# A change to a kernel

A Trainium2 kernel in raw Bass. Each change is traced through the code before it is run; then its result is given, and at the end why.

## The inputs

From the reference program:

~~~python
D_MODEL = 1024
BATCH = 1
SEQ = 256
DEPTH = 1
SSD_INNER = 2 * D_MODEL
SSD_HEAD_DIM = 64
SSD_HEADS = SSD_INNER // SSD_HEAD_DIM
SSD_GROUPS = 8
SSD_HEADS_PER_GROUP = SSD_HEADS // SSD_GROUPS
SSD_STATE = 128
SSD_CONV = 4
SSD_CHUNK = 128
SSD_CONV_DIM = SSD_INNER + 2 * SSD_GROUPS * SSD_STATE
SC_WIDTH = D_MODEL
SC_KERNEL = 3
N_EXPERTS = 64
TOP_K = 8
N_EXPERT_GROUPS = 8
TOPK_EXPERT_GROUPS = 4
D_EXPERT = 256
ROUTED_SCALE = 2.5
MOE_BLOCK = 128
LN_EPS = 1e-5
RMS_EPS = 1e-5
ALPHA = (2.0 * DEPTH) ** 0.25
BETA = (8.0 * DEPTH) ** -0.25
_IN_SIZES = (SSD_INNER, SSD_CONV_DIM, SSD_HEADS, SC_WIDTH, SC_WIDTH, SC_WIDTH, D_MODEL, D_MODEL)
IN_COLS = int(sum(_IN_SIZES))
IN_SPLITS = [int(v) for v in np.cumsum(_IN_SIZES)[:-1]]
DEPTH_2 = 2
HEAD_DIM = 64
FOX_HEADS = 8
FOX_WIDTH = FOX_HEADS * HEAD_DIM
POOL_GROUPS = 4
POOL_WINDOWS = (2, 4, 8, 16)
POOL_WIDTH = D_MODEL - FOX_WIDTH
POOL_GROUP_DIM = POOL_WIDTH // POOL_GROUPS
Q_BLOCK = 128
DECAY_LORA = 64
def setup_inputs(seed=0):
    out = dict(first_inputs(seed))
    for name, value in second_inputs(seed + 1).items():
        if name != "x":
            out[name + "_2"] = value
    return out
def setup_inputs(seed=0):
    import zlib
    import numpy as np
    out = dict(_drawn_inputs(seed))
    spreads = {}
    factors = {'ssd_conv_b': 8.0,
     'ssd_D': 7.569,
     'ssd_norm_w': 2.861,
     'hy_q_gain_2': 4.024,
     'hy_k_gain_2': 4.089,
     'rw_k_k_2': 6.462,
     'rw_ln_b_2': 6.932}
    for name, (base, spread) in spreads.items():
        noise = np.random.default_rng([zlib.crc32(name.encode()), seed]).standard_normal(out[name].shape)
        drawn = base * np.exp(spread * noise) if base else spread * noise
        out[name] = __import__('jax').numpy.asarray(drawn.astype(out[name].dtype))
    for name, factor in factors.items():
        out[name] = (out[name] * factor).astype(out[name].dtype)
    return out
~~~

## The kernel

This version passes the check below. Parts that the changes do not touch are left out, as marked.

~~~python
from contextlib import ExitStack
import concourse.bass as bass
from concourse import mybir
F32 = mybir.dt.float32
F32R = mybir.dt.float32r
I32 = mybir.dt.int32
ALU = mybir.AluOpType
ACT = mybir.ActivationFunctionType
AX_X = mybir.AxisListType.X
P = 128
T = 256
NT = T // P
D = 1024
# ... lines 14 to 21 left out
EXPERTS = 64
# ... lines 23 to 30 left out
CH = 64
# ... lines 32 to 36 left out
SLOTS = 6
TW = 2048
BANKS = 8
R_BUFS = (3, 14)
TILE_STAGES = [("ada1", 8), ("z", 8), ("xbc", 16), ("sc", 12), ("gates", 8), ("sc_out", 4), ("gate1a", 2), ("gate1b", 2),
               ("ssd_out", 8),
               ("w_o", 4), ("ada2", 8), ("gate2a", 2), ("moe", 3), ("gate2b", 2), ("hy_in", 10), ("hy_out", 4),
               ("ffn0", 3 * (D_FF // F_E)), ("rw_r", 4), ("rw_k", 4), ("rw_v", 4), ("rw_o", 4),
               ("ffn1", 3 * (D_FF // F_E))]
UNIT_STAGES = [("ada1", 8), ("h1T", 4), ("z", 8), ("dt", 3), ("xbc", 32), ("sc", 24), ("dec", 2), ("gates", 16), ("xsT", 8),
               ("BT", 2), ("ssd", 64), ("gate1a", 2), ("sc_out", 8), ("gate1b", 2), ("yT", 8), ("ssd_out", 8), ("w_o", 4),
               ("ada2", 8), ("gate2a", 2), ("h2T", 4), ("router", 3), ("gate2b", 2), ("moe", 0), ("a0T", 4), ("f", 3), ("hy_in", 10), ("qkT", 4),
# ... lines 49 to 63 left out
TILES = starts(TILE_STAGES)
UNITS = starts(UNIT_STAGES)
N_TILES = TILES["end"]
EXPERTS_BEFORE = {"moe": 0, "ffn0": 1, "ffn1": 1 + D_FF // F_E}
EXPERTS_OF = {"moe": 1, "ffn0": D_FF // F_E, "ffn1": D_FF // F_E}
SPLIT = ("z", "xbc", "sc", "gates", "ssd_out", "sc_out", "w_o", "moe", "hy_in", "hy_out", "ffn0", "rw_r", "rw_k", "rw_v", "rw_o", "ffn1")
ADA_ROWS = {"ada1": 0, "gate1a": 8, "gate1b": 10, "ada2": 12, "gate2a": 20, "gate2b": 22}
NEXT = {"ffn0": "rw_r"}
FIRST_STEP = starts([("solo", 8), ("mixed", 16), ("narrow", 12)])
FIRST_UNIT = starts([("solo", 8), ("pair", 16), ("quad", 40), ("over", 40)])
STEPS, W_UNITS, OVER = FIRST_STEP["end"], FIRST_UNIT["end"], FIRST_UNIT["end"] - EXPERTS
# ... lines 75 to 81 stand in the diff
def sets_of(i):
    n = ORDER[:i].count(ORDER[i])
    pair, quad, over = (FIRST_UNIT[name] for name in ("pair", "quad", "over"))
    mixed, narrow = FIRST_STEP["narrow"] - FIRST_STEP["mixed"], STEPS - FIRST_STEP["narrow"]
    return {"solo": [n], "mixed": [pair + n, quad + n, over + n],
            "narrow": [quad + mixed + 2 * n, quad + mixed + 2 * n + 1, over + mixed + narrow + n, over + mixed + n]}[ORDER[i]]
def groups_of(i):
    cuts = {"solo": [(0, 0, P)], "mixed": [(0, 0, 32), (0, 32, 64), (1, 64, 96), (2, 96, P)],
            "narrow": [(h, GROUP * h, GROUP * h + GROUP) for h in range(4)]}[ORDER[i]]
    return [(first_of(i) + h, slice(at, end)) for h, at, end in cuts]
FIRSTS = [sum(len(sets_of(n)) for n in range(i)) for i in range(STEPS)]
def first_of(i):
    return FIRSTS[i]
# ... lines 95 to 104 stand in the diff
    order = [("x", 0, 0), ("x", 0, 1)]
    for i in range(STEPS):
        order.append(("gu", i, 0))
# ... lines 108 to 116 left out
def mu(kind, i, n=0):
    return MOE[kind, i, n]
# ... lines 119 to 175 left out
ROUTE = starts([("iota", P), ("row", 16), ("part", 1), ("base", EXPERTS)])
ROWS = P * STEPS
OVER_COL = STEPS - FIRST_STEP["mixed"]
# ... lines 179 to 186 left out
def build(nc, a, out, dbg=None):
    with ExitStack() as ctx:
        ring_at = (nc.sbuf_base + 31) // 32 * 32
        ring = ctx.enter_context(nc.sbuf_tensor("ring", [P, SLOTS, TW], F32))
        ring_lo = nc.alloc_sbuf_tensor_at("ring_lo", [P, SLOTS, TW], F32R, offset=ring_at)
        arena_at = (nc.sbuf_base + 31) // 32 * 32
        arena = ctx.enter_context(nc.sbuf_tensor("arena", [P, 16 * TW], F32))
        arena_r = nc.alloc_sbuf_tensor_at("arena_r", [P, (R_BUFS[1] - R_BUFS[0]) * TW], F32R,
                                          offset=arena_at + R_BUFS[0] * TW * 4)
        last_r = nc.alloc_sbuf_tensor_at("last_r", [P, 2, TW], F32R, offset=arena_at + 14 * TW * 4)
# ... lines 197 to 206 left out
        def sem(name):
            if name not in sems:
                sems[name] = ctx.enter_context(nc.semaphore(name))
            return sems[name]
# ... lines 211 to 249 left out
        def full(eng, stage, i):
            eng.wait_ge(sem(f"ps_full{bank(stage, i)}"), use(stage, i) + 1)
# ... lines 252 to 266 left out
        def loaded(pe, stage, i, rounds=0):
            pe.wait_ge(sem(f"w_loaded{slot(stage, i)}"), ((TILES[stage] + i) // SLOTS + 1 + rounds) * 16)
        def used(mm, stage, i):
            mm.then_inc(sem(f"w_used{slot(stage, i)}"), 1)
        def splits(stage, i, rounds=0):
            s, n = slot(stage, i), i // SLOTS + 1
            for name, width in TILE_STAGES:
                if name == stage:
                    break
                if name in SPLIT:
                    n += sum((TILES[name] + m) % SLOTS == s for m in range(width))
# ... lines 278 to 289 left out
        for s in range(SLOTS):
            sem(f"w_loaded{s}")
            sem(f"w_used{s}")
# ... lines 293 to 311 left out
        b14, b15 = buf(14), buf(15)
        ssdp = b15[:, 0:456]
        rows1 = b15[:, 456:616]
        router_w = b15[:, 616:1128].rearrange("p (k e) -> p k e", e=EXPERTS)
# ... lines 316 to 325 left out
        cb_masked = b15[:, 1128:1384].rearrange("p (s n) -> p s n", s=2)
        y_part = b15[:, 1384:1896].rearrange("p (s n) -> p s n", s=2)
# ... lines 328 to 343 left out
        def routing(name, n):
            return b15[:, 1128 + route_small[name]:1128 + route_small[name] + n]
        key, expert_rows = pairs_of(routing("key", 16)), routing("rows", 192)
        key_gate, pair_no, slot_no = routing("key_gate", 16), routing("pair_no", 16), routing("slot_no", 16)
        key_int, pair_int = routing("key_int", 16).bitcast(I32), routing("pair_int", 16).bitcast(I32)
# ... lines 349 to 360 left out
        route = buf(1)[:, D + 256:D + 256 + ROUTE["end"]]
        table = buf(1)[:, D + 512:2 * D]
# ... lines 363 to 374 stand in the diff
        y_high, y_low = (w.rearrange("p (s n) -> p s n", s=2) for w in (rbuf(3), last_r[:, 1, :]))
        places_of = last_r[:, 0, 1536:2048].rearrange("p (s n) -> p s n", s=2)
        tok_at = table[:, 3 * STEPS + W_UNITS:5 * STEPS + W_UNITS].rearrange("p (t n) -> p t n", t=NT)
# ... lines 378 to 393 left out
        def hi_of(stage, i):
            return w_hi[slot(stage, i)] if stage in ("ffn0", "ffn1") else high3[(TILES[stage] + i) % 3]
# ... lines 396 to 406 left out
        pool_w = b15[:, 256:768].rearrange("p (g n) -> p g n", g=4)
        rows2 = b15[:, 64:200]
# ... lines 409 to 414 left out
        g2a, g2b = b14[:, D:2 * D], b15[0:32, D:2 * D]
# ... lines 416 to 423 left out
        mq = [b.rearrange("p (h s n) -> p h s n", h=8, s=4) for b in (b15, twin[:, 0:TW], spare[:, 1, :], buf(13))]
# ... lines 425 to 440 left out
        def _(sp):
            def tile(n):
                if n >= SLOTS:
                    sp.wait_ge(sem(f"w_used{n % SLOTS}"), n // SLOTS)
                sp.dma_start(ring[:, n % SLOTS, :], a["weights"][n]).then_inc(sem(f"w_loaded{n % SLOTS}"), 16)
            after_moe = TILES["hy_in"]
            for n in range(after_moe):
                tile(n)
            def after_rows(n):
                w = [w for w, s in ring_sets.items() if n % SLOTS in (s, s + 1, s + 2)][0]
                if n % SLOTS == ring_sets[w] + 2:
                    full(sp, "moe", mu("y", last_step(w), 1))
# ... lines 453 to 458 stand in the diff
                tile(n)
            sp.wait_ge(sem("acc_read"), 8)
            sp.dma_start(out[0].rearrange("(t p) n -> p t n", p=P), x).then_inc(sem("out_stored"), 16)
            sp.wait_ge(sem("out_stored"), 16)
            if dbg:
                for i, (name, ap) in enumerate(dbg):
                    src = {"arena": arena[:], "small": small[:]}[name]
                    sp.dma_start(ap, src).then_inc(sem("dbg"), 16)
                    sp.wait_ge(sem("dbg"), 16 * (i + 1))
        @block.gpsimd
        def _(pool):
            def row(dst, src):
                return pool.dma_start(dst, src.to_broadcast([P, src.shape[1]]))
            pool.dma_start(sml("c", 24), a["c"]).then_inc(sem("c_in"), 16)
            pool_step = Steps(pool, "pool_order")
            pool.dma_start(x, a["x"][0].rearrange("(t p) n -> p t n", p=P)).then_inc(sem("x_in"), 16)
# ... lines 475 to 477 left out
            pool.dma_start(b15[:, 616:1128], a["router_w"]).then_inc(sem("params1_in"), 16)
            row(rows1, a["rows1"]).then_inc(sem("params1_in"), 16)
# ... lines 480 to 487 left out
            rest_of_tiles("z", TILES["sc_out"] + 2 - TILES["z"], TILES["xbc"] - TILES["z"])
# ... lines 489 to 526 left out
            row(buf(7), a["ln1"]).then_inc(sem("ln_in"), 16)
            def gather(i):
                if i >= 3:
                    full(pool, "moe", mu("x", i - 3, 1))
                pool.indirect_dma_start(x_rows[i % 3], None, h2_rows,
                                        bass.IndirectOffsetOnAxis(ap=x_at[:, row_of(i):row_of(i) + 1], axis=0),
# ... lines 533 to 582 stand in the diff
            pool.wait_ge(sem("combined"), STEPS)
            pool.dma_start(b15[:, 768:1024], a["f_w"]).then_inc(sem("hy_params_in"), 16)
            row(b15[:, 64:200], a["rows2"]).then_inc(sem("hy_params_in"), 16)
            pool.dma_start(b15[:, 256:768], a["pool_w"]).then_inc(sem("hy_params_in"), 16)
            pool.dma_start(b14, a["bands"]).then_inc(sem("hy_params_in"), 16)
            all_read(pool, "hy_out", 4)
            pool.dma_start(buf(0, 2)[:, 0:KC * 288], a["lora1"]).then_inc(sem("lora_in"), 16)
# ... lines 590 to 596 stand in the diff
            row(buf(6)[:, 0:D], a["rw_kk_ka"][:, D:2 * D]).then_inc(sem("ka_rk_in"), 16)
            row(buf(7)[:, 0:D], a["rw_rk"]).then_inc(sem("ka_rk_in"), 16)
# ... lines 599 to 605 left out
            row(buf(12), a["rw_ln"]).then_inc(sem("rw_ln_in"), 16)
# ... lines 607 to 619 left out
        def _(pe):
# ... lines 621 to 625 left out
            def used_late(stage, i):
                late.append(f"w_used{slot(stage, i)}")
# ... lines 628 to 635 left out
            def product_tok(stage, lhs, unit, tile, ready=None, quarter_ready=None, by_quarter=None):
                for t in range(NT):
                    claim(pe, stage, unit + t)
                for half in range(2):
# ... lines 640 to 643 left out
                    for t in range(NT):
                        for k in range(4 * half, 4 * half + 4):
# ... lines 646 to 649 left out
                            head, mm = three(pb(stage, unit + t), [part[:, k, tokens(t)] for part in lhs], stage,
# ... lines 651 to 728 left out
            def experts(stage):
                before, count = EXPERTS_BEFORE[stage], EXPERTS_OF[stage]
                def gate_up(e, j, rounds, t, warm, turned=None):
                    if warm:
                        pe.wait_ge(sem(f"hid{t}"), before + e)
                    for k in range(KC):
                        if turned and k % 2 == 0:
                            was_read(pe, turned, k // 2)
                        tile = gate_up_tile(j, k // 4)
                        if t == 0 and k % 4 == 0:
                            split(stage, tile, rounds)
                        head, mm = three(ps[:, 5 - t, :], (hT_hi[:, k, tokens(t)], hT_lo[:, k, tokens(t)]),
                                         stage, tile, slice((k % 4) * 512, (k % 4 + 1) * 512), k == 0, k == KC - 1)
                        if k == 0:
                            carry(head)
                        if t == NT - 1 and k == 3:
                            used(mm, stage, tile)
                    mm.then_inc(sem(f"gu_full{t}"), 1)
                    if t == NT - 1:
                        used_late(stage, tile)
# ... lines 749 to 757 left out
                def down(e, tile, rounds, t, first, last):
                    pe.wait_ge(sem(f"hidT{t}"), before + e + 1)
                    if t == 0:
                        split(stage, tile, rounds)
                    for f in range(2):
                        for half in range(2):
                            fs = slice(f * P, (f + 1) * P)
                            head, mm = three(ps[:, 2 * t + half, :], (hidT_hi[:, t, fs], hidT_lo[:, t, fs]), stage, tile,
                                             slice(f * D + half * 512, f * D + half * 512 + 512),
                                             first and f == 0, last and f == 1)
                            if f == 0 and half == 0:
                                carry(head)
                    mm.then_inc(sem(f"down_done{t}"), 1)
                    if t == NT - 1:
                        used_late(stage, tile)
                def step(e, j, rounds=0, first=False, second=False):
                    warm = not first or before > 0
                    gate_up(e, j, rounds, 0, warm, turned=first and TURNED[stage])
                    if not first:
                        turn_hidden(e - 1, 1, warm)
                        down(e - 1, down_tile(j - 1), rounds, 0, second, False)
                    gate_up(e, j, rounds, 1, warm)
                    turn_hidden(e, 0, warm)
                    if not first:
                        down(e - 1, down_tile(j - 1), rounds, 1, second, False)
# ... lines 783 to 790 left out
                if stage == "moe":
# ... lines 792 to 804 left out
                    down(0, 2, 0, 0, True, True)
                    row_table()
                    banks_read((4, 5))
                    down(0, 2, 0, 1, True, True)
# ... lines 809 to 817 left out
                down(count - 1, down_tile(count - 1, True), 0, 0, False, True)
                down(count - 1, down_tile(count - 1, True), 0, 1, False, True)
# ... lines 820 to 867 left out
            def row_table():
                for half in range(2):
                    pe.wait_ge(sem("marks"), 5 + half)
                    mm = slot_table(row_sums, row_mark, range(8 * half, 8 * half + 8))
# ... lines 872 to 878 stand in the diff
                        claim(pe, "moe", mu("x", i, b))
                        for k in range(4):
                            mm = pe.transpose(pb("moe", mu("x", i, b))[:, k * P:(k + 1) * P],
                                              x_rows[i % 3][:, (4 * b + k) * P:(4 * b + k + 1) * P], ident)
                            if k == 0:
                                carry(mm)
# ... lines 885 to 909 stand in the diff
                            for h, (s, at) in enumerate(groups_of(i)):
                                mm = pe.matmul(pb("moe", mu("y", i, n))[at, :], hid_cols[:, i % 2, f, at],
                                               dn_w[s % SETS][:, f * D + n * 512:f * D + n * 512 + 512],
                                               start=(f == 0), stop=(f == 1), skip_group_check=True)
                                if n == f == h == 0:
                                    carry(mm)
                        filled(mm, "moe", mu("y", i, n))
                def combine(i):
# ... lines 918 to 920 left out
                    for t in range(NT):
                        for n in range(2):
                            for part in (y_high, y_low):
                                mm = pe.matmul(ps[:, 2 * t + n, :], places_of[:, i % 2, tokens(t)],
                                               part[:, i % 2, n * 512:(n + 1) * 512], start=False,
# ... lines 926 to 930 left out
                pe.wait_ge(sem("tables"), 3)
                for i in range(STEPS):
                    gate_up(i)
                    if i:
                        down(i - 1)
# ... lines 936 to 940 left out
                down(STEPS - 1)
                combine(STEPS - 2)
                combine(STEPS - 1)
            def partial(stage, u):
                claim(pe, stage, 2 * u)
                dst = pb(stage, 2 * u)
                for k in range(KC):
# ... lines 948 to 955 left out
                    if k == 3:
                        used(mm, stage, 2 * u)
                        for half in range(0 if stage == "ada1" else 2):
                            pe.wait_ge(sem("b_ada_in"), 16)
                            r = ADA_ROWS[stage] + 2 * u + half
                            pe.matmul(dst[32 * half:32 * half + 32, 256 * half:256 * half + 256],
                                      ident[0:24, r:r + 1].to_broadcast([24, 32]), ada_bias, start=False, stop=False,
# ... lines 963 to 1101 left out
            stack("f", b15[:, 768:1024].rearrange("p (k m) -> p k m", m=HEADS), HEADS, (hT_hi, hT_lo), rounded="a0_lo")
            for u in range(5):
                product_tok("hy_in", (hT_hi, hT_lo), 2 * u, 2 * u)
# ... lines 1105 to 1177 left out
                            quarter_ready=lambda q: pe.wait_ge(sem("variant_lo"), q + 1))
            for n, stage in ((1, "rw_k"), (2, "rw_v")):
# ... lines 1180 to 1186 stand in the diff
            small_product("la", 0, pb("la", 0)[64:128, 0:T], [(lora1[:, k, 64:128], variant[0][:, k, :]) for k in range(KC)])
# ... lines 1188 to 1194 stand in the diff
            for i in range(4):
                cols, t = slice(i // 2 * 512, i // 2 * 512 + 512), i % 2
                small_product("w2", i, pb("w2", i), [(lora_wa[0:64, tokens(t)], lora2[0:64, cols])])
# ... lines 1198 to 1204 stand in the diff
                                                     (lora_g2[:, tokens(t)], g2b[:, cols])])
            pe.wait_ge(sem("logw"), 1)
# ... lines 1207 to 1397 left out
        def _(act):
# ... lines 1399 to 1413 left out
            def round_tile(stage, i, rounds=0, turn=False):
                loaded(act, stage, i, rounds)
                s = slot(stage, i)
                if turn or (stage not in ("ffn0", "ffn1", "moe") and i >= 3):
                    act.wait_ge(sem(f"w_used{slot(stage, i - 3)}"), (TILES[stage] + i - 3) // SLOTS + 1)
# ... lines 1419 to 1505 left out
            def routed():
# ... lines 1507 to 1520 left out
                for i in range(STEPS):
# ... lines 1522 to 1524 left out
                    fn(sg_s[:, i % 2, :], pb("moe", mu("gu", i))[:, 0:F_E], ACT.Silu).then_inc(sem("sg_s"), 1)
# ... lines 1526 to 1534 left out
                round_tile("hy_in", 0)
                y_rounded(STEPS - 1)
                round_tile("hy_in", 1)
# ... lines 1538 to 1678 left out
            round_tiles("moe", 0, 1)
# ... lines 1680 to 1684 left out
            round_tile("moe", 2)
# ... lines 1686 to 1698 left out
            round_tile("hy_in", 2)
            stacked_sums("f")
            for t in range(NT):
                round_tile("hy_in", 3 + t)
                root_of_squares(t)
            hy = [q_tok, k_tok, v_tok, og, u_tok]
            for i in range(10):
# ... lines 1706 to 1710 left out
                    round_tile("hy_in", 7)
                    root(32)
                    round_tile("hy_in", 8)
                elif i % 2 == 0 and i:
                    round_ahead("hy_in", i // 2, 10)
                if i == 8:
                    act.wait_ge(sem(f"w_used{slot('hy_in', 7)}"), (TILES["hy_in"] + 7) // SLOTS + 1)
                    round_tile("hy_out", 0)
                    act.wait_ge(sem(f"w_used{slot('hy_in', 8)}"), (TILES["hy_in"] + 8) // SLOTS + 1)
# ... lines 1720 to 1879 left out
        def _(dve):
            step = Steps(dve, "dve_order")
            ts, tt, stt = dve.tensor_scalar, dve.tensor_tensor, dve.scalar_tensor_tensor
            M, A, S = ALU.mult, ALU.add, ALU.subtract
# ... lines 1884 to 1939 left out
            def modulation(stage):
                for u in range(4):
                    part = h_tok[:, :, u // 2 * 512:(u // 2 + 1) * 512]
                    full(dve, stage, 2 * u + 1)
                    mod = rows(pb(stage, 2 * u + 1), NT)
                    if u % 2 == 0:
                        step.read(stt(out=part, in0=mod, scalar=1.0, in1=part, op0=A, op1=M), stage, 2 * u + 1)
                    else:
                        step.read(tt(part, mod, part, A), stage, 2 * u + 1)
# ... lines 1949 to 1952 left out
            def rest_of_tile(stage, i, rounds=0):
                s = slot(stage, i)
                dve.wait_ge(sem(f"w_hi{s}"), splits(stage, i, rounds))
                tt(ring_lo[:, s, :], ring[:, s, :], hi_of(stage, i).bitcast(F32), S).then_inc(sem(f"w_split{s}"), 1)
# ... lines 1957 to 1964 left out
            def hT_parts(stage, gain=None, lo=13):
                for i in range(4):
# ... lines 1967 to 1969 left out
                    for c in range(chunks):
                        if gain is None:
                            at = slice(i * 512, (i + 1) * 512)
                            step.read(tt(rbuf(lo)[:, at], pb(stage, i), rbuf(4)[:, at].bitcast(F32), S), stage, i)
                        else:
                            j = 2 * i + c
                            ins = stt(out=hT_lo[:, j, :], in0=pb(stage, i)[:, c * T:(c + 1) * T],
                                      scalar=gain[:, j:j + 1], in1=hT_hi[:, j, :].bitcast(F32), op0=M, op1=S)
# ... lines 1978 to 1987 left out
            def placed(weigh):
# ... lines 1989 to 1992 left out
                part = route[:, ROUTE["part"]:ROUTE["part"] + 1]
# ... lines 1994 to 2001 left out
                step(tt(number, number, part[0:EXPERTS, :], A))
# ... lines 2003 to 2006 left out
                step(tt(excess, cnt, cap, S))
                step(ts(excess, excess, 1.0 / GROUP, None, M))
                step(ts(steps_over, numbers[:, 0:8], excess, None, ALU.is_lt))
# ... lines 2010 to 2016 stand in the diff
                weigh()
                dve.wait_ge(sem("slots"), 3)
                step(ts(owned, numbers[:, 0:OVER], upto_col, None, ALU.is_ge))
                step(tt(moved, upto_col, extra, S))
                step(ts(moved, moved, float(GROUP), float(ROWS), M, A))
                step(tt(moved, moved, cap, S))
                step(tt(moved, moved, base, S))
# ... lines 2024 to 2026 left out
                step(dve.tensor_copy(expert_rows, expert_sums))
                step(stt(out=w_at[:, EXPERTS:W_UNITS], in0=owner_sums, scalar=float(P),
                         in1=part.to_broadcast([P, OVER]), op0=M, op1=A), "tables")
                base_row, cap_row, moved_row = (rows(expert_rows[:, EXPERTS * v:EXPERTS * (v + 1)], NT) for v in range(3))
# ... lines 2031 to 2037 left out
            def experts(stage):
# ... lines 2039 to 2043 left out
                def hidden(e, t):
                    dve.wait_ge(sem(f"hidT_hi{t}"), before + e + 1)
                    tt(hidT_lo[:, t, :], ps[:, 6 + t, 0:T], hidT_hi[:, t, :].bitcast(F32), S).then_inc(sem(f"hidT{t}"), 1)
# ... lines 2047 to 2077 left out
            dve.wait_ge(sem("x_in"), 16)
# ... lines 2079 to 2095 left out
            def h1_rest(half):
                for c in range(4 * half, 4 * half + 4):
                    hT_hi_seen[0] += 1
                    dve.wait_ge(sem("hT_hi"), hT_hi_seen[0])
                    tt(h1_lo[:, c, :], h1_whole[:, c, :], hT_hi[:, c, :].bitcast(F32), S).then_inc(sem("h1_lo"), 1)
            def z0_rest(k):
# ... lines 2102 to 2106 left out
                tt(ring_lo[:, s, cols], ring[:, s, cols], hi_of("z", 0)[:, cols].bitcast(F32),
                   S).then_inc(sem("z0_split" if k < 3 else f"w_split{s}"), 1)
# ... lines 2109 to 2244 left out
            rest_of_tiles("moe", 0, 1)
# ... lines 2246 to 2277 left out
            rest_of_tile("moe", 2)
# ... lines 2279 to 2325 left out
                read(dve.tensor_copy(x_cols[:, 4:8, :], pb("moe", mu("x", i, 1)).rearrange(
                    "p (k n) -> p k n", n=P)), "moe", mu("x", i, 1))
# ... lines 2328 to 2359 left out
            rest_of_tile("hy_in", 0)
            for stage in ("gate2a", "gate2b"):
                was_read(dve, stage, 1)
            for t in range(NT):
                part = merged_rows[:, t, :]
# ... lines 2365 to 2375 left out
            rest_of_tile("hy_in", 1)
# ... lines 2377 to 2386 left out
            def a0_rest(i):
                for c in range(2 * i, 2 * i + 2):
                    hT_hi_seen[0] += 1
                    dve.wait_ge(sem("hT_hi"), hT_hi_seen[0])
                    tt(hT_lo[:, c, :], a0_whole[:, c, :], hT_hi[:, c, :].bitcast(F32), S).then_inc(sem("a0_lo"), 1)
# ... lines 2392 to 2396 left out
            rest_of_tile("hy_in", 2)
# ... lines 2398 to 2402 left out
                rest_of_tile("hy_in", 3 + t)
# ... lines 2404 to 2423 left out
            rest_of_tile("hy_in", 7)
# ... lines 2425 to 2429 left out
            rest_of_tile("hy_in", 8)
# ... lines 2431 to 2435 left out
            rest_of_tile("hy_in", 9)
# ... lines 2437 to 2463 left out
            step(tt(rbuf(13)[:, 0:D], buf(13)[:, 0:D], rbuf(4)[:, 0:D].bitcast(F32), S), "lo_catT")
            for i in range(2):
                at = slice(D + i * 512, D + (i + 1) * 512)
                dve.wait_ge(sem("hi_catT"), i + 2)
                step.read(tt(rbuf(13)[:, at], pb("attT", i), rbuf(4)[:, at].bitcast(F32), S), "attT", i)
# ... lines 2469 to 2496 left out
            def shift(q):
                c = slice(2 * q, 2 * q + 2)
                was_read(dve, "r0T", q)
                step(tt(shifted[:, c, 1:T], hT[:, c, 0:T - 1], hT[:, c, 1:T], S))
                step(ts(shifted[:, c, 0:1], hT[:, c, 0:1], -1.0, None, M))
            def rest_of_quarter(q):
                dve.wait_ge(sem("variant_hi"), q + 1)
                at = slice(q * 512, (q + 1) * 512)
                step(tt(rbuf(6)[:, at], buf(6)[:, at], rbuf(11)[:, at].bitcast(F32), S), "variant_lo")
# ... lines 2506 to 2510 left out
            def rest_of_variant(n, half):
                dve.wait_ge(sem("variant_hi"), 2 * n + half + 3)
                at = slice(half * D, (half + 1) * D)
                step(tt(rbuf(6 + n % 2)[:, at], buf(6 + n % 2)[:, at], rbuf(11 + n % 2)[:, at].bitcast(F32), S),
# ... lines 2515 to 2524 left out
            for n, m in enumerate((2, 3, 1, 4, 5), 1):
# ... lines 2526 to 2533 left out
                if 1 <= n < 4:
                    rest_ahead("rw_r", 2 * n - 2, 12)
# ... lines 2536 to 2542 stand in the diff
                    step(dve.tensor_reduce(sml("sq", 32), heads(buf(12)), AX_X, A))
                    step(ts(sml("sq", 32), sml("sq", 32), 1e-24, None, ALU.max), "root_asked")
# ... lines 2545 to 2565 left out
            for i in range(4):
                cols, t = slice(i // 2 * 512, i // 2 * 512 + 512), i % 2
                full(dve, "L", i)
                step(tt(a_til[:, t, cols], pb("L", i), logw[:, t, cols], S), "l_before")
# ... lines 2570 to 2580 left out
            step(tt(heads(buf(10)), heads(buf(10)), spread(v_mean, HD), S), "v_centred")
# ... lines 2582 to 2585 left out
            def tile_squares(t):
                step(tt(tile_heads(b15, t), tile_heads(b14, t), tile_heads(b14, t), M))
            def tile_spread(t):
                step(dve.tensor_reduce(sml("sq", 16, 16 * t), tile_heads(b15, t), AX_X, A))
# ... lines 2590 to 2596 left out
            def masked_products(q):
                for i in range(4):
                    full(dve, "rk", rk("ab", q, i))
                    pair = mq[q].rearrange("p (i j) (k s) n -> p i j k (s n)", j=2, k=2)[:, 2 * (i // 2):2 * (i // 2) + 2, i % 2, :, :]
                    read(tt(pair, pb("rk", rk("ab", q, i)).rearrange("p (i k n) -> p i k n", i=2, k=2),
                            rw_mask.unsqueeze(1).unsqueeze(1).to_broadcast([P, 2, 2, 2 * CH]), M), "rk", rk("ab", q, i))
# ... lines 2603 to 2606 left out
            def level(q, lv):
# ... lines 2608 to 2610 left out
                elif lv < 4:
                    if lv == 1:
                        dve.wait_ge(sem("rk_zero"), q + 1)
                    for b in range(2):
                        part = mq[q][:, 4 * b:4 * b + 4, :, :]
                        full(dve, "rk", rk(f"x{lv}", q, b))
                        read(tt(part[:, :, 1:3, :], pb("rk", rk(f"x{lv}", q, b)).rearrange("p (h s n) -> p h s n", h=4, s=2),
                                part.rearrange("p h (u v) n -> p h u v n", u=2)[:, :, :, 0, :], A),
# ... lines 2619 to 2697 left out
def _consts(np):
# ... lines 2699 to 2709 left out
    row, col = j % CH, np.arange(CH)[None, :]
    put("cum", ((j <= s) & same).astype(f))
    put("low", (col < row).astype(f))
    put("rw", np.concatenate([row < col, row <= col], 1).astype(f))
    put("eye", (row == col).astype(f))
# ... lines 2715 to 2724 left out
def _weights(np, v):
    out = np.empty((N_TILES, P, TW), np.float32)
# ... lines 2727 to 2730 left out
    def tok_tiles(w):
        for u in range(w.shape[1] // 512):
            for h in range(2):
                put(w[h * 512:(h + 1) * 512, u * 512:(u + 1) * 512].reshape(4, P, 512).transpose(1, 0, 2).reshape(P, TW))
    def feat_tiles(w):
        for u in range(w.shape[1] // 256):
            put(w[:, u * 256:(u + 1) * 256].reshape(8, P, 256).transpose(1, 0, 2).reshape(P, TW))
    def experts(each):
        waiting = None
        for g, u, d in each:
            tok_tiles(np.concatenate([g, u], 1))
            if waiting is not None:
                put(waiting)
            waiting = d.reshape(2, P, D).transpose(1, 0, 2).reshape(P, TW)
# ... lines 2745 to 2749 left out
    tok_tiles(np.concatenate(halves(0), 1))
# ... lines 2751 to 2758 left out
    for j in range(8):
        put(so[:, j * P:(j + 1) * P].reshape(16, P, P).transpose(1, 0, 2).reshape(P, TW))
    tok_tiles(v["w_o"][0])
    tok_tiles(np.concatenate(halves(3 * D), 1))
# ... lines 2763 to 2778 left out
def _route(np):
# ... lines 2780 to 2782 left out
    for t in range(NT):
        for j in range(8):
            c[:, ROUTE["row"] + 8 * t + j] = 8 * (t * P + p) + j + 1
    c[:, ROUTE["part"]] = p
    for i in range(STEPS):
        for unit, col in {"solo": ((0, 0),), "mixed": ((0, 0), (1, 2 * GROUP)), "narrow": ((0, 0), (1, GROUP))}[ORDER[i]]:
            c[:, ROUTE["base"] + sets_of(i)[unit]] = P * row_of(i) + col
    return c
def kernel(**v):
# ... lines 2792 to 2798 left out
    def ada_rows(b):
        m = b.reshape(2, 3, 2, 512)
        return np.concatenate([part.reshape(-1, 256) for i in range(2)
                               for part in (m[i, 1, 0], m[i, 0, 0], m[i, 1, 1], m[i, 0, 1], m[i, 2])], 0)
    def by_k(w):
        return w.reshape(KC, P, -1).transpose(1, 0, 2).reshape(P, -1)
# ... lines 2805 to 2816 stand in the diff
            v["ssd_conv_w"][0].reshape(4, 32, P).transpose(2, 1, 0).reshape(P, -1), cols(v["ssd_conv_b"]),
            v["sc_conv_w"][0].reshape(3, 8, P).transpose(2, 1, 0).reshape(P, -1), cols(v["ssd_norm_w"])], 1),
        "router_w": by_k(v["router_w"][0]),
        "rows1": np.concatenate([v["ssd_dt_bias"], v["ssd_A_log"], v["ssd_D"], v["router_bias"]], 1),
        "ln1": np.concatenate([v["ln1_g"], v["ln1_b"]], 1), "ln2": np.concatenate([v["ln2_g"], v["ln2_b"]], 1),
        "p2_params": np.concatenate([cols(v["mix_norm_2"]), cols(v["ffn_norm_2"]), cols(v["hy_pool_scale_2"]),
                                     cols(v["rw_mu_2"][0]), cols(v["ln2_g"]), cols(v["ln2_b"])], 1),
        "f_w": by_k(np.pad(hy[:, 4 * FOX_W:4 * FOX_W + FOX_H], ((0, 0), (0, HEADS - FOX_H)))),
        "rows2": np.concatenate([v["hy_f_bias_2"], v["hy_q_gain_2"], v["hy_k_gain_2"]], 1),
        "pool_w": v["hy_pool_w_2"][0].transpose(1, 0, 2).reshape(P, -1),
        "lora1": by_k(np.concatenate([v["rw_w1_2"][0], v["rw_a1_2"][0], v["rw_g1_2"][0]], 1)),
        "lora2": np.concatenate([v["rw_w2_2"][0], v["rw_a2_2"][0]], 0),
        "g2": v["rw_g2_2"][0],
        "rw_w0a0": np.concatenate([v["rw_w0_2"], v["rw_a0_2"]], 1),
        "rw_kk_ka": np.concatenate([v["rw_k_k_2"], v["rw_k_a_2"]], 1),
        "rw_rk": v["rw_r_k_2"].reshape(1, D),
        "rw_ln": np.concatenate([v["rw_ln_w_2"], v["rw_ln_b_2"]], 1),
# ... lines 2834 to 2844 left out
~~~

## The check

Each version is built for the chip and then run in the instruction-level simulator with its race detector on. The run must end, and the outputs must be finite and agree with the reference within bounds. A version can fail by a data race, a semaphore race, a deadlock, NaN or inf, wrong values, a read of memory that it has not written, or a refusal by the build. The simulator fills memory that was never written with NaN and refuses most reads of bytes that still belong to an earlier tile.

## Change 1, to the kernel above

~~~diff
--- before.py
+++ after.py
@@ -75,7 +75,7 @@
 GROUP = 32
 SETS = 6
 AHEAD = 3
-ORDER = [{"S": "solo", "X": "mixed", "Z": "narrow"}[c] for c in "SSZZSZXXXSZXXXXSZZSZZSZXXXXSZXZXXZXX"]
+ORDER = [{"S": "solo", "X": "mixed", "Z": "narrow"}[c] for c in "SSXXSZSZXZSZXZSZXXZXZXZXZSZSZXXXXXXX"]
 UNUSED = float(1 << 20)
 def row_of(i):
     return FIRST_STEP[ORDER[i]] + ORDER[:i].count(ORDER[i])
@@ -95,10 +95,12 @@
 STEP_OF = [i for i in range(STEPS) for _ in sets_of(i)]
 def weights_of(s):
     return sets_of(STEP_OF[s])[s - first_of(STEP_OF[s])]
+def by_sync(s):
+    return weights_of(s) < EXPERTS - 2
 def after_step(i):
     return [s for s in range(SETS, W_UNITS) if STEP_OF[s - SETS] == i]
-def requests(i):
-    return sum(len(sets_of(n)) for n in range(i % AHEAD, i + 1, AHEAD))
+def requests(i, sync):
+    return sum(by_sync(s) == sync for s in range(W_UNITS) if STEP_OF[s] in range(i % AHEAD, i + 1, AHEAD))
 def last_step(w):
     return max(STEP_OF[s] for s in range(w, W_UNITS, SETS))
 def moe_units():
@@ -363,12 +365,11 @@
         gate_tab = table[:, 0:STEPS]
         y_at, x_at = (table[:, STEPS * i:STEPS * (i + 1)].bitcast(I32) for i in (1, 2))
         w_at = table[:, 3 * STEPS:3 * STEPS + W_UNITS].bitcast(I32)
+        w_row = table[:, 5 * STEPS + W_UNITS:5 * STEPS + W_UNITS + EXPERTS].bitcast(I32)
         ring_sets = {2: 3, 5: 0}
         def ring_set(s):
             return ring[:, ring_sets[s]:ring_sets[s] + 2, :].rearrange("p s n -> p (s n)")
         gu_w = [buf(9, 2), buf(7, 2), ring_set(2), spare.rearrange("p s n -> p (s n)"), buf(5, 2), ring_set(5)]
-        def gu_half(s, half):
-            return gu_w[s % SETS][:, half * TW:(half + 1) * TW]
         dn_w = [buf(11), buf(12), ring[:, 5, :], twin[:, 0:TW], buf(13), ring[:, 2, :]]
         x_rows = [buf(4)[:, 0:D], buf(4)[:, D:2 * D], buf(0)[:, 0:D]]
         x_cols = buf(0)[:, D:2 * D].rearrange("p (k n) -> p k n", n=P)
@@ -453,6 +454,46 @@
                 else:
                     full(sp, "moe", mu("gu", last_step(w)))
                 tile(n)
+            def row_of_weights(s):
+                w = weights_of(s)
+                return bass.ds(sp.value_load(w_row[0:1, w:w + 1], min_val=0, max_val=(EXPERTS - 1) * P), P)
+            def gate_up(s):
+                sp.dma_start(gu_w[s % SETS], a["moe_gu"][row_of_weights(s), :]).then_inc(sem(f"gu_in{STEP_OF[s] % AHEAD}"), 16)
+            def down(s):
+                sp.dma_start(dn_w[s % SETS], a["moe_dn"][row_of_weights(s), :]).then_inc(sem(f"dn_in{STEP_OF[s] % AHEAD}"), 16)
+            def weights(s):
+                gate_up(s)
+                down(s)
+            sp.wait_ge(sem("tables"), 1)
+            sp.wait_ge(sem("x1_ready"), 1)
+            for s in (0, 1):
+                if by_sync(s):
+                    weights(s)
+            for s in (3, 4, 5):
+                sp.wait_ge(sem(f"w_used{s}"), (TILES["hy_in"] - 1 - s) // SLOTS + 1)
+            if by_sync(2):
+                weights(2)
+            sp.wait_ge(sem("down_done1"), 1)
+            for s in (1, 2):
+                sp.wait_ge(sem(f"w_used{s}"), (TILES["hy_in"] - 1 - s) // SLOTS + 1)
+            for s in (5, 3):
+                if by_sync(s):
+                    weights(s)
+            sp.wait_ge(sem("tables"), 4)
+            if by_sync(4):
+                weights(4)
+            for i in range(STEPS):
+                mine = [s for s in after_step(i) if by_sync(s)]
+                if mine:
+                    full(sp, "moe", mu("gu", i))
+                for s in mine:
+                    gate_up(s)
+                if i:
+                    mine = [s for s in after_step(i - 1) if by_sync(s)]
+                    if mine:
+                        full(sp, "moe", mu("y", i - 1, 1))
+                    for s in mine:
+                        down(s)
             for n in range(after_moe, after_moe + SLOTS):
                 after_rows(n)
             for n in range(after_moe + SLOTS, N_TILES):
@@ -533,50 +574,46 @@
                                         bounds_check=T - 1, oob_is_err=False).then_inc(sem(f"x_in{i % 3}"), 16)
             def rows_at(s):
                 return bass.IndirectOffsetOnAxis(ap=w_at[:, weights_of(s):weights_of(s) + 1], axis=0)
-            def gate_up(s, half):
-                pool.indirect_dma_start(gu_half(s, half), None, a[f"moe_gu{half}"], rows_at(s), bounds_check=EXPERTS * P - 1,
-                                        oob_is_err=False).then_inc(sem(f"gu{half}_in{STEP_OF[s] % AHEAD}"), 16)
-            def weights(s):
-                for half in range(2):
-                    gate_up(s, half)
-                down(s)
+            def gate_up(s):
+                pool.indirect_dma_start(gu_w[s % SETS], None, a["moe_gu"], rows_at(s), bounds_check=EXPERTS * P - 1,
+                                        oob_is_err=False).then_inc(sem(f"x_in{STEP_OF[s] % 3}"), 16)
             def down(s):
                 pool.indirect_dma_start(dn_w[s % SETS], None, a["moe_dn"], rows_at(s), bounds_check=EXPERTS * P - 1,
-                                        oob_is_err=False).then_inc(sem(f"dn_in{STEP_OF[s] % AHEAD}"), 16)
-            pool.wait_ge(sem("tables"), 1)
-            pool.wait_ge(sem("x1_ready"), 1)
-            weights(0)
-            weights(1)
-            for s in (3, 4, 5):
-                pool.wait_ge(sem(f"w_used{s}"), (TILES["hy_in"] - 1 - s) // SLOTS + 1)
-            weights(2)
+                                        oob_is_err=False).then_inc(sem(f"over_dn_in{STEP_OF[s] % AHEAD}"), 16)
+            def weights(s):
+                gate_up(s)
+                down(s)
             pool.wait_ge(sem("h2_stored"), 16)
             pool.wait_ge(sem("tables"), 3)
+            pool.wait_ge(sem("x1_ready"), 1)
             gather(0)
             gather(1)
+            for s in (0, 1, 2):
+                if not by_sync(s):
+                    weights(s)
             pool.wait_ge(sem("down_done1"), 1)
             for s in (1, 2):
                 pool.wait_ge(sem(f"w_used{s}"), (TILES["hy_in"] - 1 - s) // SLOTS + 1)
-            weights(5)
-            weights(3)
+            for s in (5, 3):
+                if not by_sync(s):
+                    weights(s)
             pool.wait_ge(sem("tables"), 4)
             gather(2)
-            weights(4)
+            if not by_sync(4):
+                weights(4)
             for i in range(STEPS):
                 if i + 3 < STEPS:
                     gather(i + 3)
-                if after_step(i):
-                    pool.wait_ge(sem("gu_first"), i + 1)
-                for s in after_step(i):
-                    gate_up(s, 0)
-                if after_step(i):
+                mine = [s for s in after_step(i) if not by_sync(s)]
+                if mine:
                     full(pool, "moe", mu("gu", i))
-                for s in after_step(i):
-                    gate_up(s, 1)
+                for s in mine:
+                    gate_up(s)
                 if i:
-                    if after_step(i - 1):
+                    mine = [s for s in after_step(i - 1) if not by_sync(s)]
+                    if mine:
                         full(pool, "moe", mu("y", i - 1, 1))
-                    for s in after_step(i - 1):
+                    for s in mine:
                         down(s)
             full(pool, "moe", mu("gu", STEPS - 1))
             row(buf(0), a["ln2"]).then_inc(sem("ln_in"), 16)
@@ -590,7 +627,7 @@
             pool.dma_start(buf(1)[:, 512:512 + D], a["lora2"]).then_inc(sem("lora_in"), 16)
             pool.dma_start(b14[:, D:2 * D], a["g2"][0:P, :]).then_inc(sem("lora_in"), 16)
             pool.dma_start(b15[0:32, D:2 * D], a["g2"][P:160, :]).then_inc(sem("lora_in"), 16)
-            row(b15[:, 0:D], a["rw_kk_ka"][:, 0:D]).then_inc(sem("kk_in"), 16)
+            row(b15[:, 0:D], a["rw_kk_ka"][:, 0:D]).then_inc(sem("lora_in"), 16)
             full(pool, "r0T", 3)
             row(buf(3), a["rw_w0a0"]).then_inc(sem("w0a0_in"), 16)
             full(pool, "lg", 1)
@@ -872,7 +909,7 @@
                 mm.then_inc(sem("slots"), 1)
             def routed():
                 def turn_rows(i):
-                    pe.wait_ge(sem(f"x_in{i % 3}"), 16 * (i // 3 + 1))
+                    pe.wait_ge(sem(f"x_in{i % 3}"), 16 * (i // 3 + 1 + requests(i, False)))
                     if i == 1:
                         pe.wait_ge(sem("tables"), 4)
                     for b in range(2):
@@ -885,25 +922,27 @@
                         filled(mm, "moe", mu("x", i, b))
                 def gate_up(i):
                     claim(pe, "moe", mu("gu", i))
+                    if requests(i, True):
+                        pe.wait_ge(sem(f"gu_in{i % AHEAD}"), 16 * requests(i, True))
                     for k in range(KC):
                         if k % 4 == 0:
-                            pe.wait_ge(sem(f"gu{k // 4}_in{i % AHEAD}"), 16 * requests(i))
                             was_read(pe, "moe", mu("x", i, k // 4))
                         for h, (s, at) in enumerate(groups_of(i)):
                             mm = pe.matmul(pb("moe", mu("gu", i))[at, :], x_cols[:, k, at],
-                                           gu_half(s, k // 4)[:, k % 4 * 512:k % 4 * 512 + 512], start=(k == 0),
+                                           gu_w[s % SETS][:, k * 512:(k + 1) * 512], start=(k == 0),
                                            stop=(k == KC - 1), skip_group_check=True)
                             if k == h == 0:
                                 carry(mm)
-                        if k == 3:
-                            mm.then_inc(sem("gu_first"), 1)
                     filled(mm, "moe", mu("gu", i))
                 def turn_hid(i):
                     was_read(pe, "moe", mu("gu", i))
                     turn("moe", mu("hid", i), [hid_s[:, i % 2, f * P:(f + 1) * P] for f in range(2)])
                 def down(i):
                     was_read(pe, "moe", mu("hid", i))
-                    pe.wait_ge(sem(f"dn_in{i % AHEAD}"), 16 * requests(i))
+                    if requests(i, True):
+                        pe.wait_ge(sem(f"dn_in{i % AHEAD}"), 16 * requests(i, True))
+                    if requests(i, False):
+                        pe.wait_ge(sem(f"over_dn_in{i % AHEAD}"), 16 * requests(i, False))
                     for n in range(2):
                         claim(pe, "moe", mu("y", i, n))
                         for f in range(2):
@@ -1180,7 +1219,7 @@
                 for u in range(2):
                     product_tok(stage, (variant_hi[n % 2], variant_lo[n % 2]), 2 * u, 2 * u,
                                 ready=lambda half: pe.wait_ge(sem("variant_lo"), 2 * n + half + 3))
-            pe.wait_ge(sem("lora_in"), 64)
+            pe.wait_ge(sem("lora_in"), 80)
             pe.wait_ge(sem("variant"), 10)
             small_product("lw", 0, pb("lw", 0)[0:64, 0:T], [(lora1[:, k, 0:64], variant[1][:, k, :]) for k in range(KC)])
             pe.wait_ge(sem("variant"), 12)
@@ -1188,7 +1227,7 @@
             pe.wait_ge(sem("variant"), 14)
             small_product("lg", 0, pb("lg", 0)[:, 0:T], [(lora1[:, k, 128:256], variant[1][:, k, :]) for k in range(KC)])
             small_product("lg", 1, pb("lg", 1)[0:32, 0:T], [(lora1[:, k, 256:288], variant[1][:, k, :]) for k in range(KC)])
-            pe.wait_ge(sem("lora_in"), 64)
+            pe.wait_ge(sem("lora_in"), 80)
             was_read(pe, "lw", 0)
             was_read(pe, "la", 0)
             all_read(pe, "lg", 2)
@@ -1198,7 +1237,7 @@
             for i in range(4):
                 cols, t = slice(i // 2 * 512, i // 2 * 512 + 512), i % 2
                 small_product("a2", i, pb("a2", i), [(lora_wa[64:128, tokens(t)], lora2[64:128, cols])])
-            pe.wait_ge(sem("lora_in"), 64)
+            pe.wait_ge(sem("lora_in"), 80)
             for i in range(4):
                 cols, t = slice(i // 2 * 512, i // 2 * 512 + 512), i % 2
                 small_product("g2", i, pb("g2", i), [(lora_g[:, tokens(t)], g2a[:, cols]),
@@ -2010,7 +2049,8 @@
                 step(dve.tensor_reduce(extra, steps_over, AX_X, A), "marks")
                 dve.wait_ge(sem("slots"), 2)
                 step(stt(out=w_at[:, 0:EXPERTS], in0=rank_sums, scalar=float(P),
-                         in1=part.to_broadcast([P, EXPERTS]), op0=M, op1=A), "tables")
+                         in1=part.to_broadcast([P, EXPERTS]), op0=M, op1=A))
+                step(ts(w_row[0:1, :], w_at[0:1, 0:EXPERTS], (EXPERTS - 1) * P, None, ALU.min), "tables")
                 step(stt(out=larger, in0=numbers[:, 0:EXPERTS], scalar=order,
                          in1=route[0:EXPERTS, ROUTE["base"]:ROUTE["base"] + EXPERTS], op0=ALU.is_equal, op1=M))
                 step(dve.tensor_reduce(base, larger, AX_X, A))
@@ -2536,7 +2576,7 @@
                     if n < 3:
                         rest_ahead("rw_r", 2 * n - 1, 12)
                 if n == 3:
-                    dve.wait_ge(sem("kk_in"), 16)
+                    dve.wait_ge(sem("lora_in"), 80)
                     all_read(dve, "rw_k", 4)
                     step(tt(kk, k_hat, rows(b15[:, 0:D], NT), M))
                     step(tt(buf(12), buf(13), buf(13), M))
@@ -2805,12 +2845,11 @@
     def expert_rows(w):
         return w.reshape(EXPERTS, -1, P, w.shape[2]).transpose(0, 2, 1, 3).reshape(EXPERTS * P, -1)
     o_dt = INNER + XBC
-    gate_up = expert_rows(np.concatenate([v["w_gate"][0], v["w_up"][0]], 2))
     hy = v["hy_w_in_2"][0]
     arrays = {
         "x": v["x"], "c": np.concatenate([cols(v["c"])] + [cols(v["b_ada"].reshape(2, 3, D)[0, n]) for n in (1, 0)], 1), "consts": _consts(np), "bands": _bands(np), "weights": _weights(np, v),
         "b_ada": ada_rows(v["b_ada"]), "route": _route(np),
-        "moe_gu0": gate_up[:, :TW], "moe_gu1": gate_up[:, TW:],
+        "moe_gu": expert_rows(np.concatenate([v["w_gate"][0], v["w_up"][0]], 2)),
         "moe_dn": expert_rows(v["w_down"][0]),
         "ssd_params": np.concatenate([
             by_k(v["w_in"][0][:, o_dt:o_dt + HEADS]),
~~~

### Trace

1. Hunks in order.
 - `ORDER`: a new step sequence, which changes `sets_of`, `STEP_OF` and `first_of`.
 - `by_sync` is added, and `requests(i, sync)` now counts per issuer.
 - `w_row`, a new int32 row inside `table`; `gu_half` is removed.
 - SP: new weight loads through `value_load`, on semaphores `gu_in{0..2}` and `dn_in{0..2}`.
 - Pool: keeps the units with weights number 62 and up, on `x_in{0..2}` and `over_dn_in{0..2}`; `gu_first` is gone.
 - PE: `turn_rows`, `gate_up` and `down` have new counts.
 - `kk_in` is folded into `lora_in`; waits go from 64 to 80 in PE and one DVE wait changes.
 - DVE: one extra `ts` writes `w_row` and carries the first "tables" increment.
 - Host: `moe_gu` replaces the two halves.

2. Unit numbers. `FIRST_UNIT` gives solo 0, pair 8, quad 24, over 64, end 104, so `W_UNITS` is 104 and `OVER` 40. `FIRST_STEP` gives solo 0, mixed 8, narrow 24, end 36. A solo step has 1 set, a mixed step 3, a narrow step 4. The required tally is 8 S, 16 X, 12 Z. A hand tally of the repetitive tail of the new string is error-prone, and it comes out one Z short of 36 letters. If that were real, `ORDER[i]` would fail on import. It is left as a minor risk, and the prefix `SSXXSZSZ` is what the next steps use.

3. First trips of `STEP_OF`. Old prefix `SSZZ`: s=0 is step 0, s=1 is step 1, s=2..5 are step 2. New prefix `SSXX`: s=0 is step 0, s=1 is step 1, s=2,3,4 are step 2, s=5,6,7 are step 3. The six initial sets therefore no longer fit in steps 0 to 2. Unit s=5 now belongs to step 3.

4. `w_row` bytes. `table` is `buf(1)[:, D + 512:2 * D]`, 512 columns. `w_row` covers 5*36+104=284 to 348. `tok_at` ends at 5*36+104=284, so they abut without overlap. The first "tables" increment sits on the `ts` after the `stt` that writes `w_at`. SP does `sp.wait_ge(sem("tables"), 1)` before any `value_load`. On partition 0 the value is `rank_sums`*128, clamped by min to 63*128, and `bass.ds(..., P)` stays inside 64*128 rows. This closes. The later "tables" counts of 3 and 4 are unchanged because the number of increments is unchanged.

5. Issuer of each early unit. `weights_of(0)`=0, `weights_of(1)`=1. Step 2 is mixed n=0: [8, 24, 64], so s=2 and s=3 go to SP and s=4 to Pool. Step 3 is mixed n=1: [9, 25, 65], so s=5 and s=6 go to SP and s=7 to Pool.

6. Semaphore of s=5. SP `gate_up(s)` increments `gu_in{STEP_OF[s] % AHEAD}`. For s=0 that is 0 % 3 = 0, and for s=5 it is 3 % 3 = 0. Both land on `gu_in0`, and both downs on `dn_in0`. Can both be in flight while PE waits for step 0?
 SP issues s=0 after "tables" 1 and "x1_ready". It then waits on `w_used3..5`, `down_done1` ≥ 1 and `w_used1..2`, and issues s=5. None of these is a wait on `gu_in0` or follows from the completion of the s=0 load.
 PE waits `gu_in0` ≥ 16 * `requests(0, True)` = 16 in `gate_up(0)`, inside `routed()`. `down_done1` is raised earlier in PE's program, by `down(0, 2, 0, 1, True, True)` of the shared expert, so SP is free to issue s=5 before PE has passed that wait.

7. Does SP queue order close it? The Trainium skill's DMA page says that completion is not FIFO per issuing engine. It also says that when two DMAs in flight share a semaphore, the later one's early engine completions can fill the count; it advises one semaphore per in-flight slot. So `gu_in0` ≥ 16 can be met by a mix of s=0 and s=5 increments while part of `gu_w[0]` is still landing. The two units share `dn_in0` ≥ 16 in `down(0)` as well. In the old order s=5 was step 2 and went to index 2, whose wait counts all four sets of step 2, so the overlap is new. The suspicion stands.

8. Later trips. A unit s of step i+3 is issued after `full(..., mu("gu", j))` with j = `STEP_OF[s-6]`. Trouble needs j < i, that is three consecutive steps between with 5 sets or fewer. Examples: s=6 is step 3 with s-6=0, step 0, so j=i=0, and PE passed `gu_in0` ≥ 16 before filling gu(0). In the middle, Z S Z sums to 9 and S Z S to 6; X X X at the end sums to 9. Only S, S, X at the start sums to 5, and no refill unit precedes it. The refills close; only the unguarded initial s=5 breaks the rule.

9. Pool's `x_in`. For step 2, `x_in2` gets gather(2) and s=4: 32, and PE waits 16*(0+1+1)=32. For step 0 it is 16, from gather(0) alone; gather(3) waits `full(pool, "moe", mu("x", 0, 1))`, which follows PE's wait. s=7 (step 3, `x_in0`) is issued after gu(0) full. This closes. `over_dn_in2` gets 16 from s=4 and PE waits 16.

10. Buffers. s=2 uses ring slots 3 and 4 plus slot 5, after `w_used3..5`. s=5 uses slots 0, 1 and 2; SP waits on `w_used1` and `w_used2`, and `down_done1` covers the last shared-expert tile. s=4 writes `buf(5, 2)` and `buf(13)` after "tables" 4, as Pool did before. Refill of `gu_w` follows gu(i) full, and refill of `dn_w` follows y(i-1,1) full. These close.

11. `lora_in`. Five DMAs give 80, and every printed wait asks for 80, so no partial count is used. `b15[:, 0:D]` for kk is covered by the DVE wait at 80. This closes.

12. Deadlock. SP's hy_in ring tiles now follow its expert loads, but PE's `gate_up` and `down` of the routed steps do not need hy_in, and ACT's `round_tile("hy_in", 0)` comes after its `for i in range(STEPS)` loop. No cycle is seen in the printed lines.

13. Weighing. The fault met first is the shared `gu_in0` between units 0 and 5: a wait for 16 that increments of either load can meet, with nothing ordering s=5 after the completion of s=0 or after the wait. `dn_in0` is shared by the same two units. In timing s=0 would normally land long before, so values would be right; the race detector is the part expected to object. The remaining chance of a pass is that the detector accepts same-queue DMAs as ordered. The forecast is a semaphore race.

Verdict before the run: it fails with a semaphore race (chance of passing: 24 in 100).

### Result

The version failed with a semaphore race.

~~~text
SemaphoreRace: PE (I-6588) waits for semaphore $126 gu_in0 >= 16, which can be met by SP (I-240) (incremented it to 16) and also by SP (I-330) (incremented it to 32): on hardware the wait may pass after either.
~~~

## Trying a fix

Step 6 found it: I-240 is likely the `gu_in0` load of unit 0, and I-330 that of unit 5, sharing the count PE tests at 16. SP must wait for unit 0's completed `gu_in0` load before unit 5; `dn_in0` gets the same wait.

~~~diff
--- before.py
+++ after.py
@@ -477,4 +477,6 @@
             for s in (1, 2):
                 sp.wait_ge(sem(f"w_used{s}"), (TILES["hy_in"] - 1 - s) // SLOTS + 1)
+            sp.wait_ge(sem("gu_in0"), 16)
+            sp.wait_ge(sem("dn_in0"), 16)
             for s in (5, 3):
                 if by_sync(s):
~~~

Both increments of unit 5 now come after the unit 0 increments that PE counts, so neither wait for 16 can be met early. Unit 0 was issued earlier by SP, so the new waits form no cycle. Totals stay 48 for step 3, and every later window of three steps holds at least six units. The left-out order of `turn_rows` against Pool's loads, and left-out buffer uses, remain as risks. Chance of passing: 83 in 100.

The patched version passed the check.

The run confirms that with both SP waits in place the check finds no race; the patched version was not run on a chip. The patch cures the fault and keeps the new `ORDER`. It gives up overlap: units 5 and 3 can no longer be issued while unit 0 is in flight, though unit 3 needs no such wait. "SP must wait" is too strong: a separate semaphore for unit 5 would also do. The `dn_in0` wait was not tested alone.

## Why change 1 failed

An increment that a wait did not count is safe when it is ordered after that wait, or after the increments that the wait counted. The patch supplies the second order. Before the change unit 5 belonged to step 2 and used index 2, whose wait counted it. By the Trainium skill's DMA page a chip could start on partly landed weights.

The trace in hindsight. The forecast was right, by the right cause. Steps 3, 5, 6 and 7 decided it.

Step 2 is false: "it comes out one Z short of 36 letters". The string has 36 letters: 8 S, 16 X, 12 Z.

Step 9 names an earlier event than the one the code waits for. Unit 7 replaces unit 1 of step 1, so Pool waits for gu(1) full, which itself comes after gu(0) full; the closing holds.

The result settles that the checker does not take the increments of these two SP loads on `gu_in0` as ordered for PE's wait. No race on `dn_in0` was reported. The patched version orders that load too. Steps 6 and 12 leaned on left-out lines for where `routed()` is called and for ring waits.

To carry over. When a step order or a unit-to-step map changes, recompute which semaphore each load uses, and check that every load that a wait does not count is issued after that wait, or after the loads in its count have landed. Loads issued ahead of the main loop need the closest look: here the initial `SETS` units came to span more than `AHEAD` steps, so two of them, both issued by SP with neither order between them, shared a semaphore.
